# Gelu block stores moved from the GpSimd queue to the Sync queue, with initial credits for the gelu-store, gate-store and layer-norm semaphores

A Trainium2 kernel in raw Bass, reviewed for correctness before it was run.

## The reference

~~~python
import math
import jax, jax.numpy as jnp
from jax import lax
import numpy as np
D_MODEL = 1024
BATCH = 1
SEQ = 512
DEPTH = 2
DIFF_HEADS = 4
DIFF_QK_DIM = 32
DIFF_V_DIM = 64
MLA_HEADS = 6
MLA_Q_RANK = 256
MLA_KV_RANK = 128
MLA_NOPE_DIM = 64
MLA_ROPE_DIM = 32
MLA_V_DIM = 64
DIL_HEADS = 6
DIL_HEAD_DIM = 64
DIL_PAIRS = ((128, 1), (512, 4), (2048, 16))
BAND_BLOCK = 64
Q_BLOCK = 128
ROPE_THETA = 10000.0
A_QK_WIDTH = DIFF_HEADS * 2 * DIFF_QK_DIM
A_WIDTH = DIFF_HEADS * DIFF_V_DIM
B_WIDTH = MLA_HEADS * MLA_V_DIM
C_WIDTH = DIL_HEADS * DIL_HEAD_DIM
MIX_WIDTH = A_WIDTH + B_WIDTH + C_WIDTH
IN_WIDTH = 2 * A_QK_WIDTH + A_WIDTH + MLA_Q_RANK + MLA_KV_RANK + MLA_ROPE_DIM + 3 * C_WIDTH
PEER_HEADS = 8
PEER_N_KEYS = 128
PEER_N_EXPERTS = PEER_N_KEYS * PEER_N_KEYS
PEER_QUERY_DIM = 256
PEER_HALF_DIM = PEER_QUERY_DIM // 2
PEER_TOPK = 16
PEER_CHUNK = 128
DEEPNORM_ALPHA = (2 * DEPTH) ** 0.25
DEEPNORM_BETA = (8 * DEPTH) ** -0.25
LN_EPS = 1e-5
NEG_INF = -1e30
kernel_name = 'hybrid_diff_mla_dilated_peer_encoder'
def rms_norm(x, g):
    x32 = x.astype(jnp.float32)
    y = x32 * lax.rsqrt(jnp.mean(x32 * x32, axis=-1, keepdims=True) + LN_EPS)
    return (y * g.astype(jnp.float32)).astype(x.dtype)
def layer_norm(x, g, b):
    x32 = x.astype(jnp.float32)
    xc = x32 - jnp.mean(x32, axis=-1, keepdims=True)
    var = jnp.mean(xc * xc, axis=-1, keepdims=True)
    y = xc * lax.rsqrt(var + LN_EPS) * g.astype(jnp.float32) + b.astype(jnp.float32)
    return y.astype(x.dtype)
def rope(t, pos):
    half = t.shape[-1] // 2
    inv_freq = jnp.exp(-math.log(ROPE_THETA) * jnp.arange(half, dtype=jnp.float32) / half)
    ang = pos.astype(jnp.float32)[:, None] * inv_freq[None, :]
    cos, sin = jnp.cos(ang), jnp.sin(ang)
    t32 = t.astype(jnp.float32)
    t1, t2 = t32[..., :half], t32[..., half:]
    return jnp.concatenate([t1 * cos - t2 * sin, t2 * cos + t1 * sin], axis=-1).astype(t.dtype)
def to_heads(t, n_heads):
    b, s, _ = t.shape
    return t.reshape(b, s, n_heads, -1).transpose(0, 2, 1, 3)
def from_heads(t):
    b, h, s, d = t.shape
    return t.transpose(0, 2, 1, 3).reshape(b, s, h * d)
def dense_attention(q, k, v, scale):
    b, h, s, dk = q.shape
    nb = s // Q_BLOCK
    qb = q.reshape(b, h, nb, Q_BLOCK, dk).transpose(2, 0, 1, 3, 4)
    def block(qi):
        sc = jnp.einsum('bhqd,bhkd->bhqk', qi, k, preferred_element_type=jnp.float32) * scale
        p = jax.nn.softmax(sc, axis=-1)
        return jnp.einsum('bhqk,bhkd->bhqd', p.astype(v.dtype), v)
    o = lax.map(block, qb)
    return o.transpose(1, 2, 0, 3, 4).reshape(b, h, s, v.shape[-1])
def banded_attention(q, k, v, half, scale):
    lead = q.shape[:-2]
    length, dk = q.shape[-2], q.shape[-1]
    dv = v.shape[-1]
    nb = -(-length // BAND_BLOCK)
    lp = nb * BAND_BLOCK
    span = BAND_BLOCK + 2 * half
    pad_q = [(0, 0)] * (q.ndim - 2) + [(0, lp - length), (0, 0)]
    pad_kv = [(0, 0)] * (q.ndim - 2) + [(half, half + lp - length), (0, 0)]
    qb = jnp.pad(q, pad_q).reshape(*lead, nb, BAND_BLOCK, dk)
    starts = jnp.arange(nb) * BAND_BLOCK
    idx = starts[:, None] + jnp.arange(span)[None, :]
    kb = jnp.take(jnp.pad(k, pad_kv), idx, axis=-2)
    vb = jnp.take(jnp.pad(v, pad_kv), idx, axis=-2)
    sc = jnp.einsum('...nqd,...nkd->...nqk', qb, kb, preferred_element_type=jnp.float32) * scale
    t = jnp.arange(BAND_BLOCK)[:, None]
    j = jnp.arange(span)[None, :]
    in_band = jnp.abs(j - half - t) <= half
    key_pos = starts[:, None, None] + j[None] - half
    mask = in_band[None] & (key_pos >= 0) & (key_pos < length)
    sc = jnp.where(mask, sc, NEG_INF)
    lse = jax.nn.logsumexp(sc, axis=-1)
    p = jnp.exp(sc - lse[..., None])
    o = jnp.einsum('...nqk,...nkd->...nqd', p.astype(v.dtype), vb)
    o = o.reshape(*lead, lp, dv)[..., :length, :]
    lse = lse.reshape(*lead, lp)[..., :length]
    return o, lse
def to_strided(t, dil):
    b, h, s, d = t.shape
    return t.reshape(b, h, s // dil, dil, d).swapaxes(2, 3)
def diff_attention(q, k, v, lam, subln_g, lambda_init, pos):
    b, s, _ = q.shape
    q = rope(to_heads(q, 2 * DIFF_HEADS), pos).reshape(b, DIFF_HEADS, 2, s, DIFF_QK_DIM)
    k = rope(to_heads(k, 2 * DIFF_HEADS), pos).reshape(b, DIFF_HEADS, 2, s, DIFF_QK_DIM)
    v = to_heads(v, DIFF_HEADS)
    scale = DIFF_QK_DIM ** -0.5
    o1 = dense_attention(q[:, :, 0], k[:, :, 0], v, scale)
    o2 = dense_attention(q[:, :, 1], k[:, :, 1], v, scale)
    lam32 = lam.astype(jnp.float32)
    lam_full = (jnp.exp(jnp.sum(lam32[0] * lam32[1])) - jnp.exp(jnp.sum(lam32[2] * lam32[3]))
                + lambda_init)
    o = o1 - lam_full.astype(o1.dtype) * o2
    o = rms_norm(o, subln_g) * (1.0 - lambda_init)
    return from_heads(o)
def mla_attention(c_q, c_kv, k_rope, q_norm_g, kv_norm_g, w_uq, w_ukv, pos):
    b, s, _ = c_q.shape
    q = to_heads(rms_norm(c_q, q_norm_g) @ w_uq, MLA_HEADS)
    q = jnp.concatenate([q[..., :MLA_NOPE_DIM], rope(q[..., MLA_NOPE_DIM:], pos)], axis=-1)
    kv = to_heads(rms_norm(c_kv, kv_norm_g) @ w_ukv, MLA_HEADS)
    k_nope, v = kv[..., :MLA_NOPE_DIM], kv[..., MLA_NOPE_DIM:]
    k_pe = rope(k_rope[:, None], pos)
    k = jnp.concatenate([k_nope, jnp.broadcast_to(k_pe, (b, MLA_HEADS, s, MLA_ROPE_DIM))], axis=-1)
    o = dense_attention(q, k, v, (MLA_NOPE_DIM + MLA_ROPE_DIM) ** -0.5)
    return from_heads(o)
def dilated_attention(q, k, v, pos):
    b, s, _ = q.shape
    q = rope(to_heads(q, DIL_HEADS), pos)
    k = rope(to_heads(k, DIL_HEADS), pos)
    v = to_heads(v, DIL_HEADS)
    scale = DIL_HEAD_DIM ** -0.5
    outs, lses = [], []
    for window, dil in DIL_PAIRS:
        half = window // (2 * dil)
        o, lse = banded_attention(to_strided(q, dil), to_strided(k, dil), to_strided(v, dil), half, scale)
        outs.append(o.swapaxes(2, 3).reshape(b, DIL_HEADS, s, DIL_HEAD_DIM))
        lses.append(lse.swapaxes(2, 3).reshape(b, DIL_HEADS, s))
    wts = jax.nn.softmax(jnp.stack(lses), axis=0)
    o = jnp.einsum('pbhs,pbhsd->bhsd', wts.astype(v.dtype), jnp.stack(outs))
    return from_heads(o)
def peer_ffn(x, w_q, sub_keys, u, v):
    b, s, d = x.shape
    xt = x.reshape(-1, PEER_CHUNK, d)
    kk = PEER_TOPK
    def chunk(xc):
        c = xc.shape[0]
        q = (xc @ w_q).reshape(c, PEER_HEADS, 2, PEER_HALF_DIM)
        sc = jnp.einsum('chpd,hpnd->chpn', q, sub_keys, preferred_element_type=jnp.float32)
        top_s, top_i = lax.top_k(sc, kk)
        cand = top_s[:, :, 0, :, None] + top_s[:, :, 1, None, :]
        cand_s, cand_i = lax.top_k(cand.reshape(c, PEER_HEADS, kk * kk), kk)
        i1 = jnp.take_along_axis(top_i[:, :, 0], cand_i // kk, axis=-1)
        i2 = jnp.take_along_axis(top_i[:, :, 1], cand_i % kk, axis=-1)
        experts = i1 * PEER_N_KEYS + i2
        gates = jax.nn.softmax(cand_s, axis=-1)
        ue = jnp.take(u, experts, axis=0)
        ve = jnp.take(v, experts, axis=0)
        act = jax.nn.gelu(jnp.einsum('chkd,cd->chk', ue, xc), approximate=False)
        return jnp.einsum('chk,chkd->cd', gates.astype(xc.dtype) * act, ve)
    return lax.map(chunk, xt).reshape(b, s, d)
def setup_inputs(seed: int = 0) -> dict:
    key = jax.random.key(seed)
    ks = jax.random.split(key, 17)
    def nrm(k, shape, scale):
        return jax.random.normal(k, shape, jnp.float32) * scale
    L = DEPTH
    return {
        'x': nrm(ks[0], (BATCH, SEQ, D_MODEL), 1.0),
        'w_in': nrm(ks[1], (L, D_MODEL, IN_WIDTH), D_MODEL ** -0.5),
        'diff_lambda': nrm(ks[2], (L, 4, DIFF_QK_DIM), 0.1),
        'diff_subln_g': 1.0 + nrm(ks[3], (L, DIFF_V_DIM), 0.02),
        'mla_q_norm_g': 1.0 + nrm(ks[4], (L, MLA_Q_RANK), 0.02),
        'mla_kv_norm_g': 1.0 + nrm(ks[5], (L, MLA_KV_RANK), 0.02),
        'mla_w_uq': nrm(ks[6], (L, MLA_Q_RANK, MLA_HEADS * (MLA_NOPE_DIM + MLA_ROPE_DIM)), MLA_Q_RANK ** -0.5),
        'mla_w_ukv': nrm(ks[7], (L, MLA_KV_RANK, MLA_HEADS * (MLA_NOPE_DIM + MLA_V_DIM)), MLA_KV_RANK ** -0.5),
        'w_o': nrm(ks[8], (L, MIX_WIDTH, D_MODEL), MIX_WIDTH ** -0.5 * DEEPNORM_BETA),
        'ln1_g': 1.0 + nrm(ks[9], (L, D_MODEL), 0.02),
        'ln1_b': nrm(ks[10], (L, D_MODEL), 0.02),
        'peer_w_q': nrm(ks[11], (L, D_MODEL, PEER_HEADS * PEER_QUERY_DIM), D_MODEL ** -0.5),
        'peer_sub_keys': nrm(ks[12], (L, PEER_HEADS, 2, PEER_N_KEYS, PEER_HALF_DIM), PEER_HALF_DIM ** -0.5),
        'peer_u': nrm(ks[13], (L, PEER_N_EXPERTS, D_MODEL), D_MODEL ** -0.5),
        'peer_v': nrm(ks[14], (L, PEER_N_EXPERTS, D_MODEL), DEEPNORM_BETA),
        'ln2_g': 1.0 + nrm(ks[15], (L, D_MODEL), 0.02),
        'ln2_b': nrm(ks[16], (L, D_MODEL), 0.02),
    }
def reference(x, w_in, diff_lambda, diff_subln_g, mla_q_norm_g, mla_kv_norm_g, mla_w_uq, mla_w_ukv,
              w_o, ln1_g, ln1_b, peer_w_q, peer_sub_keys, peer_u, peer_v, ln2_g, ln2_b):
    pos = jnp.arange(x.shape[1], dtype=jnp.int32)
    sizes = (A_QK_WIDTH, A_QK_WIDTH, A_WIDTH, MLA_Q_RANK, MLA_KV_RANK, MLA_ROPE_DIM,
             C_WIDTH, C_WIDTH, C_WIDTH)
    cuts = np.cumsum(sizes)[:-1].tolist()
    for l in range(DEPTH):
        lambda_init = 0.8 - 0.6 * math.exp(-0.3 * (l + 1))
        h = x @ w_in[l]
        a_q, a_k, a_v, b_cq, b_ckv, b_kr, c_q, c_k, c_v = jnp.split(h, cuts, axis=-1)
        out_a = diff_attention(a_q, a_k, a_v, diff_lambda[l], diff_subln_g[l], lambda_init, pos)
        out_b = mla_attention(b_cq, b_ckv, b_kr, mla_q_norm_g[l], mla_kv_norm_g[l],
                              mla_w_uq[l], mla_w_ukv[l], pos)
        out_c = dilated_attention(c_q, c_k, c_v, pos)
        mix = jnp.concatenate([out_a, out_b, out_c], axis=-1) @ w_o[l]
        x = layer_norm(DEEPNORM_ALPHA * x + mix, ln1_g[l], ln1_b[l])
        ffn = peer_ffn(x, peer_w_q[l], peer_sub_keys[l], peer_u[l], peer_v[l])
        x = layer_norm(DEEPNORM_ALPHA * x + ffn, ln2_g[l], ln2_b[l])
    return x
_drawn_inputs = setup_inputs
def setup_inputs(seed=0):
    import zlib
    import numpy as np
    out = dict(_drawn_inputs(seed))
    spreads = {}
    factors = {'diff_subln_g': 2.941, 'mla_q_norm_g': 5.79, 'mla_kv_norm_g': 5.149}
    for name, (base, spread) in spreads.items():
        noise = np.random.default_rng([zlib.crc32(name.encode()), seed]).standard_normal(out[name].shape)
        drawn = base * np.exp(spread * noise) if base else spread * noise
        out[name] = __import__('jax').numpy.asarray(drawn.astype(out[name].dtype))
    for name, factor in factors.items():
        out[name] = (out[name] * factor).astype(out[name].dtype)
    return out
~~~

## The kernel before

This version passed the check below.

Parts that the change does not touch are left out, as marked.

~~~python
import math
from contextlib import ExitStack
import numpy as np
import concourse.bass as bass
from concourse import mybir
F32 = mybir.dt.float32
F32R = mybir.dt.float32r
U32 = mybir.dt.uint32
BF16 = mybir.dt.bfloat16
ALU = mybir.AluOpType
ACT = mybir.ActivationFunctionType
AX_X = mybir.AxisListType.X
ds = bass.ds
P = 128
L = 2
T = 512
D = 1024
TB = T // P
DC = D // P
AH, ADK, ADV = 4, 32, 64
BH, BNOPE, BROPE, BV = 6, 64, 32, 64
QR, KVR = 256, 128
CH, CDK = 6, 64
A_W, C_W = AH * ADV, CH * CDK
COL_AQ, COL_AK, COL_AV = 0, 256, 512
COL_CQ = 768
COL_CKV = COL_CQ + QR
COL_KR = COL_CKV + KVR
COL_C = COL_KR + BROPE
IN_W = COL_C + 3 * C_W
UQ_W = BH * (BNOPE + BROPE)
UKV_W = BH * (BNOPE + BV)
PH, NK, TOPK = 8, 128, 16
NEXP = NK * NK
ALPHA = (2 * L) ** 0.25
LN_EPS = 1e-5
IN_G, IN_N = 8, IN_W // 8
O_G, O_N = 4, D // 4
W_PER = IN_G + O_G
JA, JB, JC = 2 * AH, BH, CH
JOBS = JA + JB + JC
DK = BNOPE + BROPE
VD = 64
MAPS = JOBS * TB
QB = 2 * PH
EB = NEXP // P
ST_PER = QB + EB
UNITS = TB * PH
BLOCKS_TOPK = 2 * UNITS
WIN, WIN_T = 8, T // 8
BODY_T = 16
OH = 8
BODIES = WIN_T // BODY_T
assert IN_G * IN_N == IN_W and BLOCKS_TOPK + 2 * WIN * BODIES == EB
PRIME = 2
BIG = 1.0e30
NEG = -3.0e38
MASK_W = T + 3 * P
class Steps:
# ... lines 60 to 68 left out
    def wait_apart(self, waited):
        self.wait()
        self.eng.sem_inc(waited, 1)
def build(nc, a, out):
    ctx = ExitStack()
# ... lines 74 to 85 left out
    x_tok = keep.tile("x_tok", [P, TB, D], F32)
    t_hi = keep.tile("t_hi", [P, DC, T], F32R)
    t_lo = keep.tile("t_lo", [P, DC, T], F32R)
    ident = keep.tile("ident", [P, P], F32)
    iota = keep.tile("iota", [P, P], F32)
    zeros = keep.tile("zeros", [P, T], F32)
    zeros_bf = zeros[:].bitcast(BF16)
    neg_max = keep.tile("neg_max", [P, 2], F32)
    row_sum = keep.tile("row_sum", [P, 2, TB], F32)
    row_inv = keep.tile("row_inv", [P, 2, TB], F32)
    lat_sq = keep.tile("lat_sq", [P, 2, TB], F32)
    lat_rms = keep.tile("lat_rms", [P, 2, TB], F32)
    lat_inv = keep.tile("lat_inv", [P, 2, TB], F32)
    sub_sq = keep.tile("sub_sq", [P, TB * AH], F32)
    sub_rms = keep.tile("sub_rms", [P, TB * AH], F32)
    sub_inv = keep.tile("sub_inv", [P, TB * AH], F32)
    lam_dot = keep.tile("lam_dot", [P, 2], F32)
    lam_exp = keep.tile("lam_exp", [P, 2], F32)
    lam_neg = keep.tile("lam_neg", [P, 2], F32)
    bn = keep.tile("bn", [P, TB, 2, 6], F32)
    mean_var = keep.tile("mean_var", [P, TB, 2], F32)
    ln_dev = keep.tile("ln_dev", [P, TB], F32)
    ln_inv = keep.tile("ln_inv", [P, TB], F32)
    eps = keep.tile("eps", [P, 1], F32)
    att = Region(keep.end)
    w_raw = att.tile("w_raw", [P, 2, DC * IN_N], F32)
    h = att.tile("h", [P, TB, IN_W], F32)
    ln_rows = nc.alloc_sbuf_tensor_at("ln_rows", [P, 2, D], F32, offset=att.end)
    ln_rows_at = att.end
    q_b = att.tile("q_b", [P, TB, UQ_W], F32)
    kv_b = att.tile("kv_b", [P, TB, UKV_W], F32)
    o_all = att.tile("o_all", [P, TB, JOBS * VD], F32)
    w_uq = att.tile("w_uq", [P, 2, UQ_W], F32)
    w_ukv = att.tile("w_ukv", [P, UKV_W], F32)
    g_lat = att.tile("g_lat", [P, 4], F32)
    rope32 = att.tile("rope32", [P, 2, TB, 32], F32)
    rope64 = att.tile("rope64", [P, 2, TB, 64], F32)
    mask = att.tile("mask", [P, MASK_W], F32)
    lam_in = att.tile("lam_in", [P, 4, ADK], F32)
    sub_g = att.tile("sub_g", [P, ADV], F32)
    lam_c = att.tile("lam_c", [P, 2], F32)
    w_split = Region(att.end)
    w_hi = w_split.tile("w_hi", [P, 2, DC * IN_N], F32R)
    w_lo = w_split.tile("w_lo", [P, 2, DC * IN_N], F32R)
    hd = Region(att.end)
    lat_n = hd.tile("lat_n", [P, TB, QR + KVR], F32)
    lat_t = hd.tile("lat_t", [P, 3, T], F32)
    rq = hd.tile("rq", [P, 2, TB, 2, DK], F32)
    q_t = hd.tile("q_t", [P, 2, T], F32)
    k_t = hd.tile("k_t", [P, 2, T], F32)
    v_s = hd.tile("v_s", [P, 2, TB, VD], F32)
    sc_s = hd.tile("sc_s", [P, 2], F32)
    masked = hd.tile("masked", [P, 2, T], F32)
    probs = hd.tile("probs", [P, 2, T], F32)
    p_t = hd.tile("p_t", [P, 2, TB, P], F32)
    rt_a = lat_n[:].rearrange("p t d -> p (t d)")[:, 0:TB * 2 * 64].rearrange("p (t k d) -> p t k d", t=TB, k=2)
    rt_b = lat_n[:].rearrange("p t d -> p (t d)")[:, TB * 2 * 64:TB * 4 * 64].rearrange("p (t k d) -> p t k d", t=TB, k=2)
    kpe = hd.tile("kpe", [P, TB, BROPE], F32)
# ... lines 144 to 146 left out
    st_raw = pr.tile("st_raw", [P, 2, DC * P], F32)
    st_hi = pr.tile("st_hi", [P, 2, DC, P], F32R)
    st_lo = pr.tile("st_lo", [P, 2, DC, P], F32R)
    h_out = pr.tile("h_out", [P, 2, T], F32)
    shared = pr.end
    keys = pr.tile("keys", [P, QB, NK], F32)
    k_hi = pr.tile("k_hi", [P, QB, NK], F32R)
    k_lo = pr.tile("k_lo", [P, QB, NK], F32R)
    pq_hi = pr.tile("pq_hi", [P, 2, T], F32R)
    pq_lo = pr.tile("pq_lo", [P, 2, T], F32R)
    scores = pr.tile("scores", [P, UNITS, 2, NK], F32)
    tk = Region(pr.end)
    opt16 = tk.tile("opt16", [P, 2, TOPK, TOPK], BF16)
    wk = tk.tile("wk", [P, 2, NK], F32)
    wk2 = tk.tile("wk2", [P, 2, NK], F32)
    v16 = tk.tile("v16", [P, 2, TOPK], F32)
    x16 = tk.tile("x16", [P, 2, TOPK], U32)
    x16f = tk.tile("x16f", [P, 2, TOPK], F32)
    cand = tk.tile("cand", [P, TOPK, TOPK], F32)
    cand2 = tk.tile("cand2", [P, TOPK * TOPK], F32)
    c16 = tk.tile("c16", [P, TOPK], F32)
    ci = tk.tile("ci", [P, TOPK], U32)
    cab = tk.tile("cab", [P, 2, TOPK], U32)
    cabf = tk.tile("cabf", [P, 2, TOPK], BF16)
    eq = tk.tile("eq", [P, 2, TOPK, TOPK], F32)
    c_all = tk.tile("c_all", [P, UNITS, TOPK], F32)
    i_all = tk.tile("i_all", [P, 2, UNITS * TOPK], F32)
    e_all = tk.tile("e_all", [P, UNITS, TOPK], F32)
    c_top = tk.tile("c_top", [P, UNITS], F32)
    z_all = tk.tile("z_all", [P, 2, UNITS], F32)
    ga = Region(shared)
    g_stage = ga.tile("g_stage", [P, 2, NK, WIN_T], F32)
    gb = Region(max(tk.end, ga.end))
    i_t = gb.tile("i_t", [P, 2, T], F32)
    g_hi = gb.tile("g_hi", [P, T], F32R)
    g_lo = gb.tile("g_lo", [P, T], F32R)
    oh = gb.tile("oh", [P, OH, 3, P], F32R)
    vp = Region(keep.end)
    v_raw = vp.tile("v_raw", [P, 2, D], F32)
    v_hi = vp.tile("v_hi", [P, 2, D], F32R)
    v_lo = vp.tile("v_lo", [P, 2, D], F32R)
    g_in = vp.tile("g_in", [P, 2, T], F32)
    h_in = vp.tile("h_in", [P, 2, T], F32)
    w_f = vp.tile("w_f", [P, 2, T], F32)
    wt_hi = vp.tile("wt_hi", [P, 2, T], F32R)
    wt_lo = vp.tile("wt_lo", [P, 2, T], F32R)
    assert vp.end <= ln_rows_at
    ps = ctx.enter_context(nc.psum_tensor("ps", [P, 8, 512], F32))
    gates_d = nc.dram_tensor("gates_d", [EB, P, T], F32, kind="Internal").ap()
    gelu_d = nc.dram_tensor("gelu_d", [EB, P, T], F32, kind="Internal").ap()
    def sem(name):
        return ctx.enter_context(nc.semaphore(name))
# ... lines 199 to 205 left out
    s_gh = [sem(f"s_gh{s}") for s in range(2)]
    s_hst = [sem(f"s_hst{s}") for s in range(2)]
    s_gst = [sem(f"s_gst{s}") for s in range(2)]
    s_out = sem("s_out")
    tr_ps, tr_hi, tr_lo = sem("tr_ps"), sem("tr_hi"), sem("tr_lo")
# ... lines 211 to 215 left out
        "rope_done", "qk_tr", "q_ev", "k_ev", "s_ps", "s_min", "s_exp", "pt_ps", "pt_dve", "pt_act", "pv_done",
        "o_ev"))
    sub_ss, sub_sd, mix_ready = sem("sub_ss"), sem("sub_sd"), sem("mix_ready")
    lam_s, lam_e = sem("lam_s"), sem("lam_e")
    ln_var, ln_sd, ln_done = sem("ln_var"), sem("ln_sd"), sem("ln_done")
    keys_hi, keys_lo = sem("keys_hi"), sem("keys_lo")
    st_h, st_l, st_used = sem("st_h"), sem("st_l"), sem("st_used")
    pq_h, pq_l, sc_ps, sc_ev = sem("pq_h"), sem("pq_l"), sem("sc_ps"), sem("sc_ev")
    gelu_done = sem("gelu_done")
    topk_done, gate_sub, gate_exp, gate_ready, sel_tr, sel_act, sel_dve = (sem(n) for n in (
        "topk_done", "gate_sub", "gate_exp", "gate_ready", "sel_tr", "sel_act", "sel_dve"))
    oh_ready, g_tok, g_ev = sem("oh_ready"), sem("g_tok"), sem("g_ev")
    v_h, v_l, wt_f, wt_h, wt_l, v_used = (sem(n) for n in ("v_h", "v_l", "wt_f", "wt_h", "wt_l", "v_used"))
    ffn_done = sem("ffn_done")
    waited = sem("waited")
    dve_step, pool_step = sem("dve_step"), sem("pool_step")
    block = ctx.enter_context(nc.Block())
    @block.sync
    def _(sp):
        for dst, src in ((x_tok[:], a["x"]), (ident[:], a["ident"]), (iota[:], a["iota"])):
            sp.dma_start(dst, src).then_inc(s_x, 16)
        with sp.Fori(0, L) as l:
            sp.wait_ge(ln_done, 2 * TB * l)
            for dst, src in (
                (w_uq[:], a["mla_w_uq"][l]), (w_ukv[:], a["mla_w_ukv"][l]), (g_lat[:], a["g_lat"][l]),
                (lam_in[:], a["diff_lambda"][l].partition_broadcast(P)),
                (sub_g[:], a["diff_subln_g"][l].partition_broadcast(P)),
                (lam_c[:], a["lam_c"][l].partition_broadcast(P)),
                (rope32[:], a["rope32"]), (rope64[:], a["rope64"]), (mask[:], a["mask"]),
            ):
                sp.dma_start(dst, src).then_inc(s_lay, 16)
            def w_load(n, s, src):
                sp.wait_ge(wc_lo, W_PER * l + n + 1)
                sp.dma_start(w_raw[:, s, 0:src.shape[1]], src).then_inc(s_wraw[s], 16)
            with sp.Fori(0, IN_G // 2) as i:
                for s in range(2):
                    w_load(2 * i + s, s, a["w_in"][l, 2 * i + s])
            for k in range(O_G):
                w_load(IN_G + k, k % 2, a["w_o"][l, k])
                if k == 1:
                    sp.wait_ge(rope_done, JOBS * (l + 1))
                    sp.dma_start(ln_rows[:], a["ln1"][l].partition_broadcast(P)).then_inc(s_ln, 16)
            sp.wait_ge(pj_res, O_G * TB * (l + 1))
            sp.dma_start(keys[:], a["peer_keys"][l]).then_inc(s_keys, 16)
            def st_load(n, s, src):
                sp.wait_ge(st_l, ST_PER * l + n + 1)
                sp.dma_start(st_raw[:, s], src).then_inc(s_straw[s], 16)
            with sp.Fori(0, QB // 2) as i:
                for s in range(2):
                    st_load(2 * i + s, s, a["peer_w_q"][l, 2 * i + s])
            with sp.Fori(0, EB // 2) as i:
                for s in range(2):
                    st_load(QB + 2 * i + s, s, a["peer_u"][l, 2 * i + s])
            for s in range(2):
                sp.wait_ge(s_hst[s], 16 * (EB // 2) * (l + 1))
                sp.sem_inc(waited, 1)
                sp.wait_ge(s_gst[s], 16 * (WIN // 2) * (l + 1))
                sp.sem_inc(waited, 1)
            sp.wait_ge(st_used, ST_PER * (l + 1) + PRIME)
            sp.dma_start(ln_rows[:], a["ln2"][l].partition_broadcast(P)).then_inc(s_ln, 16)
            with sp.Fori(0, EB // 2) as i:
                for s in range(2):
                    b = 2 * i + s
                    sp.wait_ge(v_l, EB * l + b + 1)
                    sp.dma_start(v_raw[:, s], a["peer_v"][l, b]).then_inc(s_vraw[s], 16)
                    sp.wait_ge(wt_f, EB * l + b + 1)
                    sp.dma_start(g_in[:, s], gates_d[b]).then_inc(s_gh[s], 16)
                    sp.dma_start(h_in[:, s], gelu_d[b]).then_inc(s_gh[s], 16)
        sp.wait_ge(ln_done, 2 * TB * L)
        sp.dma_start(out, x_tok[:]).then_inc(s_out, 16)
        sp.wait_ge(s_out, 16)
    @block.gpsimd
    def _(pool):
        step = Steps(pool, pool_step)
        n_a, n_b, n_c = 5, 8, 5
        per = 2 + n_a * JA + 4 + n_b * JB + 2 + n_c * JC
        with pool.Fori(0, L) as l:
            pool.wait_ge(lat_qev, TB * (l + 1))
            pool.wait_ge(lat_kev, TB * (l + 1))
            pool.wait_ge(s_lay, 16 * 9 * (l + 1))
            at = per * l
            step.at(at)
            pool.sem_inc(waited, 1)
            for s in range(2):
                step.done(nc.gpsimd.memset(rq[:, s, :, :, ADK:DK], 0.0))
            step.wait_apart(waited)
            at = at + 2
            def slot_free(j):
                pool.wait_ge(qk_tr, JOBS * l + j + 1)
                pool.wait_ge(q_ev, JOBS * l + j + 1)
                pool.wait_ge(pv_done, JOBS * l + j + 1)
            def rotate(dst, src, first, second, table, w):
                nk = dst.shape[2]
# ... lines 309 to 321 left out
            def finish(s, dk, v_src):
                step.done(nc.gpsimd.memset(sc_s[:, s:s + 1], -dk ** -0.5))
                step.wait_apart(waited)
                nc.gpsimd.tensor_copy(v_s[:, s], v_src).then_inc(rope_done, 1)
            with pool.Fori(0, AH) as i:
                for s in range(2):
                    j = 2 * i + s
# ... lines 329 to 338 left out
            at = at + 4
            with pool.Fori(0, JB // 2) as i:
                for s in range(2):
                    j = 2 * i + s
# ... lines 343 to 348 left out
                           qv[:, :, :, ds(q0 + BNOPE + BROPE // 2, BROPE // 2)], rope32, BROPE)
                    step.done(nc.gpsimd.tensor_copy(rq[:, s, :, 0, 0:BNOPE], q_b[:, :, ds(q0, BNOPE)]))
                    step.done(nc.gpsimd.tensor_copy(rq[:, s, :, 1, 0:BNOPE], kv_b[:, :, ds(kv0, BNOPE)]))
                    step.done(nc.gpsimd.tensor_copy(rq[:, s, :, 1, BNOPE:DK], kpe[:]))
                    finish(s, DK, kv_b[:, :, ds(kv0 + BNOPE, BV)])
                    assert step.n == n_b
            at = at + n_b * JB
            step.at(at)
            pool.wait_ge(qk_tr, JOBS * l + JA + JB + PRIME)
            pool.sem_inc(waited, 1)
            for s in range(2):
                step.done(nc.gpsimd.memset(rq[:, s, :, :, CDK:DK], 0.0))
            step.wait_apart(waited)
            at = at + 2
            with pool.Fori(0, JC // 2) as i:
                for s in range(2):
                    j = 2 * i + s
                    step.at(at + n_c * j)
                    slot_free(j + JA + JB)
                    rotate_pair(s, COL_C, C_W, j, CDK, rope64)
                    finish(s, CDK, h[:, :, ds(j * CDK + COL_C + 2 * C_W, CDK)])
                    assert step.n == n_c
            with pool.Fori(0, EB // 2) as i:
                for s in range(2):
                    b = 2 * i + s
                    pool.wait_ge(gelu_done, EB * l + b + 1 + PRIME)
                    pool.dma_start(gelu_d[b], h_out[:, s]).then_inc(s_hst[s], 16)
    @block.scalar
    def _(act):
        act.sem_inc(q_ev, PRIME)
        act.sem_inc(s_exp, PRIME)
        act.sem_inc(pj_act, 2 * PRIME)
        act.sem_inc(gelu_done, PRIME)
        act.sem_inc(sc_ev, PRIME)
        act.sem_inc(g_ev, 4)
        act.wait_ge(eps_set, 1)
        with act.Fori(0, L) as l:
            def round_chunks(u):
                for c in range(DC):
                    act.wait_ge(tr_ps, DC * (3 * l + u) + c + 1)
                    nc.scalar.copy(t_hi[:, c], ps[:, c]).then_inc(tr_hi, 1)
            def round_group(n, s, size):
                act.wait_ge(s_wraw[s], 16 * (W_PER // 2 * l + (n - s) // 2 + 1))
                act.wait_ge(pj_ps, TB * (W_PER * l + n + 1))
                nc.scalar.copy(w_hi[:, s, 0:size], w_raw[:, s, 0:size]).then_inc(wc_hi, 1)
            def keep_h(n, s):
                for tb in range(TB // 2):
                    act.wait_ge(pj_ps, (W_PER * l + n) * TB + tb + 1 + PRIME * TB)
                    nc.scalar.copy(h[:, tb, ds(n * IN_N, IN_N)], ps[:, TB * s + tb, 0:IN_N]).then_inc(pj_act, 1)
            round_chunks(0)
            round_group(0, 0, DC * IN_N)
            with act.Fori(0, IN_G // 2 - 1) as i:
                round_group(2 * i + 1, 1, DC * IN_N)
                keep_h(2 * i, 0)
                round_group(2 * i + 2, 0, DC * IN_N)
                keep_h(2 * i + 1, 1)
            round_group(IN_G - 1, 1, DC * IN_N)
            keep_h(IN_G - 2, 0)
# ... lines 407 to 454 left out
                round_group(IN_G + k, k % 2, DC * O_N)
            def deviation(u):
                act.wait_ge(ln_var, 2 * l + u + 1)
                nc.scalar.activation(ln_dev[:], mean_var[:, :, 1], ACT.Sqrt, bias=eps[:]).then_inc(ln_sd, 1)
            deviation(0)
            act.wait_ge(s_keys, 16 * (l + 1))
            nc.scalar.copy(k_hi[:], keys[:]).then_inc(keys_hi, 1)
            round_chunks(2)
            def round_block(m, s):
                act.wait_ge(s_straw[s], (ST_PER // 2 * l + m + 1) * 16)
                act.wait_ge(st_used, ST_PER * l + 2 * m + s + 1)
                nc.scalar.copy(st_hi[:, s].rearrange("p c f -> p (c f)"), st_raw[:, s]).then_inc(st_h, 1)
            def round_query(f, s):
                act.wait_ge(st_used, ST_PER * l + f + 1 + PRIME)
                nc.scalar.copy(pq_hi[:, s], ps[:, s]).then_inc(pq_h, 1)
            def keep_scores(f, s):
                act.wait_ge(sc_ps, QB * l + f + 1)
                dst = scores[:].rearrange("p (t h) k n -> p t (h k) n", t=TB)[:, :, ds(f, 1), :]
                nc.scalar.copy(dst, ps[:, 2 + s].rearrange("p (t o n) -> p t o n", t=TB, o=1)).then_inc(sc_ev, 1)
            def gelu(m, s):
                b = 2 * m + s
                act.wait_ge(st_used, ST_PER * l + QB + b + 1 + PRIME)
                act.wait_ge(s_hst[s], (EB // 2 * l + m) * 16)
                nc.scalar.activation(h_out[:, s], ps[:, s], ACT.Gelu).then_inc(gelu_done, 1)
            round_block(0, 0)
            with act.Fori(0, QB // 2) as i:
                round_block(i, 1)
                round_query(2 * i, 0)
                round_block(i + 1, 0)
                round_query(2 * i + 1, 1)
                keep_scores(2 * i, 0)
                keep_scores(2 * i + 1, 1)
            with act.Fori(0, UNITS) as i:
                round_block(i + QB // 2, 1)
                gelu(i, 0)
                round_block(i + QB // 2 + 1, 0)
                gelu(i, 1)
            act.wait_ge(gate_sub, l + 1)
            nc.scalar.activation(e_all[:], c_all[:], ACT.Exp).then_inc(gate_exp, 1)
            for k in range(2):
                act.wait_ge(sel_tr, 3 * l + k + 1)
                nc.scalar.copy(i_t[:, k], ps[:, 5 + k]).then_inc(sel_act, 1)
            act.wait_ge(sel_tr, 3 * l + 3)
            nc.scalar.copy(g_hi[:], ps[:, 7]).then_inc(sel_act, 1)
            def keep_gates(sw, q, body):
                for g in range(BODY_T // 4):
                    act.wait_ge(g_tok, T * l + BODY_T * body + 4 * (g + 1) + OH)
                    nc.scalar.copy(g_stage[:, sw, :, ds(q * BODY_T + 4 * g, 4)],
                                   ps[:, 2 + g].rearrange("p (t n) -> p n t", t=4)).then_inc(g_ev, 1)
            def spread(w2, sw, q, last=False):
                body = (2 * w2 + sw) * BODIES + q
                m = body + UNITS
                round_block(m + QB // 2, 1)
                gelu(m, 0)
                if not last:
                    round_block(m + QB // 2 + 1, 0)
                gelu(m, 1)
                keep_gates(sw, q, body)
            def store_window(w2, sw):
                w = 2 * w2 + sw
                act.wait_ge(g_ev, T // 4 * l + WIN_T // 4 * (w + 1) + 4)
                act.dma_start(gates_d[:, :, ds(w * WIN_T, WIN_T)].rearrange("n p t -> p n t"),
                              g_stage[:, sw]).then_inc(s_gst[sw], 16)
            with act.Fori(0, WIN // 2 - 1) as w2:
                for sw in range(2):
                    act.wait_ge(s_gst[sw], (WIN // 2 * l + w2) * 16)
                    with act.Fori(0, BODIES) as q:
                        spread(w2, sw, q)
                    store_window(w2, sw)
            for sw in range(2):
                w2 = WIN // 2 - 1
                act.wait_ge(s_gst[sw], (WIN // 2 * l + w2) * 16)
                with act.Fori(0, BODIES - sw) as q:
                    spread(w2, sw, q)
                if sw:
                    spread(w2, sw, BODIES - 1, last=True)
                store_window(w2, sw)
            with act.Fori(0, EB // 2) as i:
                for s in range(2):
                    b = 2 * i + s
                    act.wait_ge(s_vraw[s], (EB // 2 * l + i + 1) * 16)
                    act.wait_ge(v_used, EB * l + b + 1)
                    nc.scalar.copy(v_hi[:, s], v_raw[:, s]).then_inc(v_h, 1)
                    act.wait_ge(wt_f, EB * l + b + 1 + PRIME)
                    nc.scalar.copy(wt_hi[:, s], w_f[:, s]).then_inc(wt_h, 1)
            deviation(1)
    @block.vector
    def _(dve):
        step = Steps(dve, dve_step)
        dve.sem_inc(wc_lo, PRIME)
        dve.sem_inc(pj_dve, 2 * PRIME)
        dve.sem_inc(k_ev, PRIME)
        dve.sem_inc(s_min, PRIME)
        dve.sem_inc(o_ev, PRIME)
        dve.sem_inc(st_l, PRIME)
        dve.sem_inc(v_l, PRIME)
        dve.sem_inc(wt_f, PRIME)
        nc.vector.memset(eps[:], LN_EPS).then_inc(eps_set, 1)
        nc.vector.memset(zeros[:], 0.0).then_inc(eps_set, 1)
        n_pre, n_sub, n_ln, n_unit, n_gate = 4, 4, 2 + TB, 25, 4
        per = n_pre + JOBS + n_sub + 2 * n_ln + 1 + UNITS * n_unit + n_gate
        with dve.Fori(0, L) as l:
            at = per * l
            def rest_chunks(u):
                for c in range(DC):
                    dve.wait_ge(tr_hi, DC * (3 * l + u) + c + 1)
                    nc.vector.tensor_tensor(t_lo[:, c], ps[:, c], t_hi[:, c].bitcast(F32),
                                            ALU.subtract).then_inc(tr_lo, 1)
            def rest_group(n, s, size):
                dve.wait_ge(wc_hi, W_PER * l + n + 1)
                nc.vector.tensor_tensor(w_lo[:, s, 0:size], w_raw[:, s, 0:size], w_hi[:, s, 0:size].bitcast(F32),
                                        ALU.subtract).then_inc(wc_lo, 1)
            def keep_h(n, s):
                for tb in range(TB // 2, TB):
                    dve.wait_ge(pj_ps, (W_PER * l + n) * TB + tb + 1 + PRIME * TB)
                    nc.vector.tensor_copy(h[:, tb, ds(n * IN_N, IN_N)], ps[:, TB * s + tb, 0:IN_N]).then_inc(pj_dve, 1)
            rest_chunks(0)
            rest_group(0, 0, DC * IN_N)
            with dve.Fori(0, IN_G // 2 - 1) as i:
                rest_group(2 * i + 1, 1, DC * IN_N)
# ... lines 575 to 619 left out
            def score(j, qb, dilated):
# ... lines 621 to 623 left out
                dve.wait_ge(s_ps, MAPS * l + n + 1)
                dve.sem_inc(waited, 1)
                nc.vector.tensor_tensor_reduce(out=masked[:, qb % 2], in0=ps[:, qb % 2], in1=table, scale=1.0,
                                               scalar=-NEG, op0=ALU.add, op1=ALU.min,
# ... lines 628 to 703 left out
            def layer_norm(u, at):
# ... lines 705 to 721 left out
                for tb in range(TB):
# ... lines 723 to 725 left out
                    nc.vector.scalar_tensor_tensor(out=xs, in0=xs, scalar=ln_inv[:, tb:tb + 1], in1=ln_rows[:, 1],
                                                   op0=ALU.mult, op1=ALU.add).then_inc(ln_done, 1)
                assert step.n == n_ln
            dve.wait_ge(pj_res, O_G * TB * (l + 1))
# ... lines 730 to 739 left out
            def rest_query(f, s):
                dve.wait_ge(pq_h, QB * l + f + 1)
                nc.vector.tensor_tensor(pq_lo[:, s], ps[:, s], pq_hi[:, s].bitcast(F32), ALU.subtract).then_inc(pq_l, 1)
            step.at(at)
# ... lines 744 to 746 left out
            rest_block(0, 0)
            with dve.Fori(0, QB // 2) as i:
                rest_block(2 * i + 1, 1)
                rest_query(2 * i, 0)
                rest_block(2 * i + 2, 0)
                rest_query(2 * i + 1, 1)
            dve.wait_ge(sc_ev, QB * (l + 1) + PRIME)
            dve.sem_inc(waited, 1)
            def top16(values, spare, src, idx):
                step.done(nc.vector.max(values[:, 0:8], src))
# ... lines 757 to 763 left out
            with dve.Fori(0, UNITS) as i:
                n = 2 * i + QB
                rest_block(n + 1, 1)
                step.at(at + n_unit * i)
# ... lines 768 to 817 left out
            at = at + n_gate
            def spread(w2, sw, q, last=False):
                body = (2 * w2 + sw) * BODIES + q
                n = 2 * (body + UNITS) + QB
                for half in range(2):
                    if half == 0:
# ... lines 824 to 826 left out
                    for k in range(BODY_T // 2):
# ... lines 828 to 832 left out
                        nc.vector.tensor_scalar(oh[:, k, 2], iota[:], i_t[:, 0, ds(t, 1)],
                                                g_lo[:, ds(t, 1)].bitcast(F32), ALU.is_equal,
                                                ALU.mult).then_inc(oh_ready, 1)
            with dve.Fori(0, WIN // 2 - 1) as w2:
                for sw in range(2):
                    with dve.Fori(0, BODIES) as q:
                        spread(w2, sw, q)
            for sw in range(2):
                with dve.Fori(0, BODIES - sw) as q:
                    spread(WIN // 2 - 1, sw, q)
            spread(WIN // 2 - 1, 1, BODIES - 1, last=True)
            with dve.Fori(0, EB // 2) as i:
                for s in range(2):
                    b = 2 * i + s
                    dve.wait_ge(s_gh[s], (EB // 2 * l + i + 1) * 32)
                    nc.vector.tensor_tensor(w_f[:, s], g_in[:, s], h_in[:, s], ALU.mult).then_inc(wt_f, 1)
                    dve.wait_ge(v_h, EB * l + b + 1)
                    nc.vector.tensor_tensor(v_lo[:, s], v_raw[:, s], v_hi[:, s].bitcast(F32),
                                            ALU.subtract).then_inc(v_l, 1)
                    dve.wait_ge(wt_h, EB * l + b + 1)
                    nc.vector.tensor_tensor(wt_lo[:, s], w_f[:, s], wt_hi[:, s].bitcast(F32),
                                            ALU.subtract).then_inc(wt_l, 1)
            dve.wait_ge(v_used, EB * (l + 1) + PRIME)
            for tb in range(TB):
                xs = x_tok[:, tb]
# ... lines 858 to 864 left out
    def _(pe):
        pe.sem_inc(pj_ps, PRIME * TB)
        pe.sem_inc(qk_tr, PRIME)
        pe.sem_inc(pt_ps, PRIME)
        pe.sem_inc(pv_done, PRIME)
        pe.sem_inc(st_used, PRIME)
        pe.sem_inc(v_used, PRIME)
        pe.sem_inc(g_tok, OH)
        pe.wait_ge(s_x, 3 * 16)
        pe.wait_ge(eps_set, 2)
        def product(dst, lhs, rhs, first, last):
            nc.tensor.matmul(dst, lhs[0], rhs[0], start=first, stop=False)
            nc.tensor.matmul(dst, lhs[0], rhs[1], start=False, stop=False)
            return nc.tensor.matmul(dst, lhs[1], rhs[0], start=False, stop=last)
        with pe.Fori(0, L) as l:
            def turn(src):
                for c in range(DC):
                    for tb in range(TB):
                        last = nc.tensor.transpose(ps[:, c, tb * P:(tb + 1) * P], src[:, tb, c * P:(c + 1) * P],
                                                   ident[:])
                    last.then_inc(tr_ps, 1)
            def group(n, s, width):
                pe.wait_ge(wc_lo, W_PER * l + n + 1 + PRIME)
                for tb in range(TB):
                    rows = slice(tb * P, (tb + 1) * P)
                    for c in range(DC):
                        cols = slice(c * width, (c + 1) * width)
                        last = product(ps[:, TB * s + tb, 0:width], (t_hi[:, c, rows], t_lo[:, c, rows]),
                                       (w_hi[:, s, cols], w_lo[:, s, cols]), c == 0, c == DC - 1)
                    last.then_inc(pj_ps, 1)
            pe.wait_ge(ln_done, 2 * TB * l)
            turn(x_tok)
            pe.wait_ge(tr_lo, DC * 3 * l + DC)
            pe.sem_inc(waited, 1)
            with pe.Fori(0, IN_G // 2) as i:
                for s in range(2):
                    n = 2 * i + s
                    pe.wait_ge(pj_act, 2 * (IN_G * l + n + 1))
                    pe.wait_ge(pj_dve, 2 * (IN_G * l + n + 1))
                    group(n, s, IN_N)
            pe.wait_ge(lat_ready, l + 1)
            for k in range(3):
                for tb in range(TB):
                    last = nc.tensor.transpose(ps[:, k, tb * P:(tb + 1) * P], lat_n[:, tb, k * P:(k + 1) * P], ident[:])
                last.then_inc(lat_tr, 1)
            pe.wait_ge(s_lay, 16 * 9 * (l + 1))
            pe.wait_ge(lat_ev, 3 * (l + 1))
            for tb in range(TB):
                bank = 4 * ((tb + 1) % 2)
                rows = slice(tb * P, (tb + 1) * P)
                if tb >= 2:
                    pe.wait_ge(lat_qev, TB * l + tb - 1)
                    pe.wait_ge(lat_kev, TB * l + tb - 1)
# ... lines 918 to 971 left out
                turn_p(j, 2)
                values(j, s, 1)
                if ahead:
                    score(j + 1, 1 - s, 1)
                turn_p(j, 3)
                values(j, s, 2)
                values(j, s, 3)
            turn_qk(0, 0)
            score(0, 0, 0)
            score(0, 0, 1)
            with pe.Fori(0, JOBS // 2 - 1) as i:
                job(2 * i, 0, True)
                job(2 * i + 1, 1, True)
            job(JOBS - 2, 0, True)
            job(JOBS - 1, 1, False)
            pe.wait_ge(mix_ready, l + 1)
            turn(o_all[:, :, A_W:A_W + D])
            pe.wait_ge(tr_lo, DC * 3 * l + 2 * DC)
            for k in range(O_G):
                if k >= 2:
                    pe.wait_ge(pj_res, TB * (O_G * l + k - 1))
                group(IN_G + k, k % 2, O_N)
            pe.wait_ge(ln_done, 2 * TB * l + TB)
            turn(x_tok)
            pe.wait_ge(tr_lo, DC * 3 * l + 3 * DC)
            pe.wait_ge(keys_lo, l + 1)
            pe.sem_inc(waited, 1)
            def stationary(n, s, dst):
                pe.wait_ge(st_l, ST_PER * l + n + 1 + PRIME)
                for c in range(DC):
                    last = product(dst, (st_hi[:, s, c], st_lo[:, s, c]), (t_hi[:, c], t_lo[:, c]), c == 0,
                                   c == DC - 1)
                last.then_inc(st_used, 1)
            def key_scores(f, s):
                pe.wait_ge(pq_l, QB * l + f + 1)
                pe.wait_ge(sc_ev, QB * l + f + 1)
                for tb in range(TB):
                    rows = slice(tb * P, (tb + 1) * P)
                    last = product(ps[:, 2 + s, tb * NK:(tb + 1) * NK], (pq_hi[:, s, rows], pq_lo[:, s, rows]),
                                   (k_hi[:, ds(f, 1)].rearrange("p o n -> p (o n)"),
                                    k_lo[:, ds(f, 1)].rearrange("p o n -> p (o n)")), True, True)
                last.then_inc(sc_ps, 1)
            with pe.Fori(0, QB // 2) as i:
                for s in range(2):
                    stationary(2 * i + s, s, ps[:, s])
                for s in range(2):
                    key_scores(2 * i + s, s)
            def experts(m, s):
                pe.wait_ge(gelu_done, EB * l + 2 * m + s + 1)
                stationary(2 * m + s + QB, s, ps[:, s])
            with pe.Fori(0, UNITS) as i:
                for s in range(2):
# ... lines 1024 to 1030 left out
            def spread(body):
                for half in range(2):
                    experts(body + UNITS, half)
                    for k in range(BODY_T // 2):
# ... lines 1035 to 1040 left out
                        nc.tensor.matmul(dst, oh[:, k, 0], oh[:, k, 2], start=False, stop=True).then_inc(g_tok, 1)
            with pe.Fori(0, WIN * BODIES) as body:
                spread(body)
            pe.wait_ge(gelu_done, EB * (l + 1) + PRIME)
            pe.wait_ge(g_ev, T // 4 * (l + 1) + 4)
            for bank in range(8):
                nc.tensor.matmul(ps[:, bank], zeros_bf[:, 0:P], zeros_bf[:, 0:T], start=True, stop=True,
                                 skip_group_check=True)
            with pe.Fori(0, EB // 2) as i:
                for s in range(2):
                    b = 2 * i + s
                    pe.wait_ge(v_l, EB * l + b + 1 + PRIME)
                    pe.wait_ge(wt_l, EB * l + b + 1)
                    for tb in range(TB):
                        rows = slice(tb * P, (tb + 1) * P)
# ... lines 1056 to 1074 left out
def kernel(**inputs):
# ... lines 1076 to 1084 left out
    arrays = {
        "x": x["x"].reshape(TB, P, D).transpose(1, 0, 2),
        "ident": np.eye(P, dtype=np.float32),
        "iota": np.tile(np.arange(P, dtype=np.float32), (P, 1)),
# ... lines 1089 to 1094 left out
        "ln1": np.stack([x["ln1_g"], x["ln1_b"]], 1), "ln2": np.stack([x["ln2_g"], x["ln2_b"]], 1),
        "peer_w_q": columns(x["peer_w_q"], QB),
        "peer_keys": x["peer_sub_keys"].transpose(0, 4, 1, 2, 3).reshape(L, P, QB, NK),
        "peer_u": x["peer_u"].reshape(L, EB, P, DC, P).transpose(0, 1, 4, 3, 2).reshape(L, EB, P, DC * P),
        "peer_v": x["peer_v"].reshape(L, EB, P, D),
    }
    nc = bacc.Bacc("TRN2", target_bir_lowering=False, num_devices=1)
    arrays = {f"in_{k}": np.ascontiguousarray(v) for k, v in arrays.items()}
    aps = {k[3:]: nc.dram_tensor(k, v.shape, mybir.dt.from_np(v.dtype), kind="ExternalInput").ap()
           for k, v in arrays.items()}
    out = nc.dram_tensor("out_tokens", (TB, P, D), F32, kind="ExternalOutput").ap()
# ... lines 1106 to 1109 left out
~~~

## The change

The change takes the stores of `h_out` to `gelu_d` off the GpSimd queue and issues them from the Sync queue, interleaved with the `peer_u` loads. Loads run one pair of blocks ahead of the stores, so the expert pipeline stays fed. It also gives `s_hst`, `s_gst` and `ln_done` a starting credit, as the other ring semaphores already have. Every wait on them then asks for a positive count, and each threshold is raised by that credit.

~~~diff
--- before.py
+++ after.py
@@ -234,9 +234,9 @@
     def _(sp):
         for dst, src in ((x_tok[:], a["x"]), (ident[:], a["ident"]), (iota[:], a["iota"])):
             sp.dma_start(dst, src).then_inc(s_x, 16)
         with sp.Fori(0, L) as l:
-            sp.wait_ge(ln_done, 2 * TB * l)
+            sp.wait_ge(ln_done, 2 * TB * l + PRIME)
             for dst, src in (
                 (w_uq[:], a["mla_w_uq"][l]), (w_ukv[:], a["mla_w_ukv"][l]), (g_lat[:], a["g_lat"][l]),
                 (lam_in[:], a["diff_lambda"][l].partition_broadcast(P)),
                 (sub_g[:], a["diff_subln_g"][l].partition_broadcast(P)),
@@ -262,15 +262,24 @@
                 sp.dma_start(st_raw[:, s], src).then_inc(s_straw[s], 16)
             with sp.Fori(0, QB // 2) as i:
                 for s in range(2):
                     st_load(2 * i + s, s, a["peer_w_q"][l, 2 * i + s])
-            with sp.Fori(0, EB // 2) as i:
-                for s in range(2):
-                    st_load(QB + 2 * i + s, s, a["peer_u"][l, 2 * i + s])
+            def gelu_store(i, s):
+                sp.wait_ge(gelu_done, EB * l + 2 * i + s + 1 + PRIME)
+                sp.dma_start(gelu_d[2 * i + s], h_out[:, s]).then_inc(s_hst[s], 16)
             for s in range(2):
-                sp.wait_ge(s_hst[s], 16 * (EB // 2) * (l + 1))
+                st_load(QB + s, s, a["peer_u"][l, s])
+            with sp.Fori(0, EB // 2 - 1) as i:
+                for s in range(2):
+                    st_load(QB + 2 * i + 2 + s, s, a["peer_u"][l, 2 * i + 2 + s])
+                for s in range(2):
+                    gelu_store(i, s)
+            for s in range(2):
+                gelu_store(EB // 2 - 1, s)
+            for s in range(2):
+                sp.wait_ge(s_hst[s], 16 * (EB // 2 * (l + 1) + 1))
                 sp.sem_inc(waited, 1)
-                sp.wait_ge(s_gst[s], 16 * (WIN // 2) * (l + 1))
+                sp.wait_ge(s_gst[s], 16 * (WIN // 2 * (l + 1) + 1))
                 sp.sem_inc(waited, 1)
             sp.wait_ge(st_used, ST_PER * (l + 1) + PRIME)
             sp.dma_start(ln_rows[:], a["ln2"][l].partition_broadcast(P)).then_inc(s_ln, 16)
             with sp.Fori(0, EB // 2) as i:
@@ -280,9 +289,9 @@
                     sp.dma_start(v_raw[:, s], a["peer_v"][l, b]).then_inc(s_vraw[s], 16)
                     sp.wait_ge(wt_f, EB * l + b + 1)
                     sp.dma_start(g_in[:, s], gates_d[b]).then_inc(s_gh[s], 16)
                     sp.dma_start(h_in[:, s], gelu_d[b]).then_inc(s_gh[s], 16)
-        sp.wait_ge(ln_done, 2 * TB * L)
+        sp.wait_ge(ln_done, 2 * TB * L + PRIME)
         sp.dma_start(out, x_tok[:]).then_inc(s_out, 16)
         sp.wait_ge(s_out, 16)
     @block.gpsimd
     def _(pool):
@@ -367,21 +376,19 @@
                     slot_free(j + JA + JB)
                     rotate_pair(s, COL_C, C_W, j, CDK, rope64)
                     finish(s, CDK, h[:, :, ds(j * CDK + COL_C + 2 * C_W, CDK)])
                     assert step.n == n_c
-            with pool.Fori(0, EB // 2) as i:
-                for s in range(2):
-                    b = 2 * i + s
-                    pool.wait_ge(gelu_done, EB * l + b + 1 + PRIME)
-                    pool.dma_start(gelu_d[b], h_out[:, s]).then_inc(s_hst[s], 16)
     @block.scalar
     def _(act):
         act.sem_inc(q_ev, PRIME)
         act.sem_inc(s_exp, PRIME)
         act.sem_inc(pj_act, 2 * PRIME)
         act.sem_inc(gelu_done, PRIME)
         act.sem_inc(sc_ev, PRIME)
         act.sem_inc(g_ev, 4)
+        for s in range(2):
+            act.sem_inc(s_gst[s], 16)
+            act.sem_inc(s_hst[s], 16)
         act.wait_ge(eps_set, 1)
         with act.Fori(0, L) as l:
             def round_chunks(u):
                 for c in range(DC):
@@ -473,9 +480,9 @@
                 nc.scalar.copy(dst, ps[:, 2 + s].rearrange("p (t o n) -> p t o n", t=TB, o=1)).then_inc(sc_ev, 1)
             def gelu(m, s):
                 b = 2 * m + s
                 act.wait_ge(st_used, ST_PER * l + QB + b + 1 + PRIME)
-                act.wait_ge(s_hst[s], (EB // 2 * l + m) * 16)
+                act.wait_ge(s_hst[s], (EB // 2 * l + m + 1) * 16)
                 nc.scalar.activation(h_out[:, s], ps[:, s], ACT.Gelu).then_inc(gelu_done, 1)
             round_block(0, 0)
             with act.Fori(0, QB // 2) as i:
                 round_block(i, 1)
@@ -516,15 +523,15 @@
                 act.dma_start(gates_d[:, :, ds(w * WIN_T, WIN_T)].rearrange("n p t -> p n t"),
                               g_stage[:, sw]).then_inc(s_gst[sw], 16)
             with act.Fori(0, WIN // 2 - 1) as w2:
                 for sw in range(2):
-                    act.wait_ge(s_gst[sw], (WIN // 2 * l + w2) * 16)
+                    act.wait_ge(s_gst[sw], (WIN // 2 * l + w2 + 1) * 16)
                     with act.Fori(0, BODIES) as q:
                         spread(w2, sw, q)
                     store_window(w2, sw)
             for sw in range(2):
                 w2 = WIN // 2 - 1
-                act.wait_ge(s_gst[sw], (WIN // 2 * l + w2) * 16)
+                act.wait_ge(s_gst[sw], (WIN // 2 * l + w2 + 1) * 16)
                 with act.Fori(0, BODIES - sw) as q:
                     spread(w2, sw, q)
                 if sw:
                     spread(w2, sw, BODIES - 1, last=True)
@@ -548,8 +555,9 @@
         dve.sem_inc(o_ev, PRIME)
         dve.sem_inc(st_l, PRIME)
         dve.sem_inc(v_l, PRIME)
         dve.sem_inc(wt_f, PRIME)
+        dve.sem_inc(ln_done, PRIME)
         nc.vector.memset(eps[:], LN_EPS).then_inc(eps_set, 1)
         nc.vector.memset(zeros[:], 0.0).then_inc(eps_set, 1)
         n_pre, n_sub, n_ln, n_unit, n_gate = 4, 4, 2 + TB, 25, 4
         per = n_pre + JOBS + n_sub + 2 * n_ln + 1 + UNITS * n_unit + n_gate
@@ -891,9 +899,9 @@
                         cols = slice(c * width, (c + 1) * width)
                         last = product(ps[:, TB * s + tb, 0:width], (t_hi[:, c, rows], t_lo[:, c, rows]),
                                        (w_hi[:, s, cols], w_lo[:, s, cols]), c == 0, c == DC - 1)
                     last.then_inc(pj_ps, 1)
-            pe.wait_ge(ln_done, 2 * TB * l)
+            pe.wait_ge(ln_done, 2 * TB * l + PRIME)
             turn(x_tok)
             pe.wait_ge(tr_lo, DC * 3 * l + DC)
             pe.sem_inc(waited, 1)
             with pe.Fori(0, IN_G // 2) as i:
@@ -990,9 +998,9 @@
             for k in range(O_G):
                 if k >= 2:
                     pe.wait_ge(pj_res, TB * (O_G * l + k - 1))
                 group(IN_G + k, k % 2, O_N)
-            pe.wait_ge(ln_done, 2 * TB * l + TB)
+            pe.wait_ge(ln_done, 2 * TB * l + TB + PRIME)
             turn(x_tok)
             pe.wait_ge(tr_lo, DC * 3 * l + 3 * DC)
             pe.wait_ge(keys_lo, l + 1)
             pe.sem_inc(waited, 1)
~~~

## The check

The check is the build for the chip, then a run in the instruction-level simulator with its race detector on. The run must end, and the outputs must be finite and agree with the reference within bounds. The ways it can end:

A. it passes
B. a data race: two accesses to the same memory (SBUF, PSUM or DRAM) that nothing orders, a PSUM bank conflict among them
C. a semaphore race: a wait that different increments can meet, or an increment or clear that is not ordered with a wait and can change what the wait sees
D. deadlock or hang: instructions wait on each other for ever, whether the build finds the cycle, the simulator stops, or the run times out
E. NaN or inf turns up in an output or on the way
F. wrong values: finite, but they differ from the reference by more than the check allows
G. a read of memory that was never written or still holds another tile's data, or an access out of bounds
H. the build refuses the kernel: no space, an operand or instruction that the hardware rules do not allow, or a check of the builder such as low-precision accumulation
I. the chip stops the program with an error

## The review, before the run

**Deadlock on the Sync queue.** This is the main risk, because Sync can now block on `gelu_done` while it still owes loads.

- Sync trip i issues loads QB+2i+2 and QB+2i+3, then stores gelu blocks 2i and 2i+1.
- `gelu(i,0)` on ScalarE follows `round_block(i+QB//2, 1)`, which is block QB+2i+1. That block was loaded in Sync trip i-1, or in the preamble for i=0.
- `gelu(i,1)` follows `round_block(i+QB//2+1, 0)`, which is block QB+2i+2. It is loaded in the same Sync trip, ahead of both stores.
- Load QB+2i+2 waits `st_l` >= QB+2i+3. With the credit of 2 this means that the rest of block QB+2i is done, which VectorE does in its previous unit or body.
- Load QB+2i+3 needs the rest of QB+2i+1, whose rounding precedes `gelu(i,0)`. No cycle forms.
- `gelu(m,s)` waits for store m-1 on its slot. Sync reaches that store before it can block on loads QB+2m+2 and QB+2m+3.
- At the top-k to spread boundary, Sync may wait on load QB+67 until VectorE starts body 32. Stores 62 and 63 are already issued and block QB+65 is already loaded, so ScalarE proceeds.

**Trip counts.** The preamble loads blocks 0 and 1, and 63 trips load 2 to 127, giving 128 loads. Stores are 63·2+2 = 128. The `last=True` body skips a rounding for which there is no load, as before.

**`s_hst`.** There is one credit of 16, then 64 stores per slot per layer.
- `gelu` waits (64l+m+1)·16, which is the credit plus every store before m. For l=1, m=0 this is 65·16, exact.
- Sync's final wait is 16·(64(l+1)+1), so 1040 and then 2064. Both are exact.
- The ScalarE credit and the Sync DMA increments are ordered. The first store waits `gelu_done` >= 3, and that third count comes from a gelu issued after the `s_hst` credits.
- Only one store per slot is in flight, since the next gelu on that slot waits for the previous store.

**`s_gst`.** The credit and the gate stores both come from ScalarE in program order. There are four stores per slot per layer. Waits of (4l+w2+1)·16 and 16·(4(l+1)+1) match.

**`ln_done`.** It gets 2 from the credit and 8 per layer, all from VectorE. The visible waits, 8l+2, 8l+4+2 and 8L+2, are all raised consistently. Omitted code could hold an unshifted wait, but `x_tok` readers are PE, Sync and VectorE itself, and their visible waits are covered.

**Buffers.**
- `h_out[:, s]`: written by gelu, read by the store after `gelu_done` >= 128l+b+3, and rewritten only after `s_hst`. Safe.
- `gelu_d`: read back after both final `s_hst` waits. The layer 1 rewrite follows layer 0's reads through `s_gh`, VectorE, `ln_done` and the later gelu. Safe.
- `v_raw`, `g_in` and `h_in` reuse the expert region only after the `s_hst`, `s_gst` and `st_used` waits.

**GpSimd running ahead.** It no longer waits for gelu in layer 0. Its layer 1 entry waits `lat_qev`, `lat_kev` and `s_lay`, which need the layer 1 projection and so everything earlier. Its `rq` memset therefore cannot touch live memory.

**Rules of the machine.** The new stores are plain fp32 copies with no cast or accumulate, so the Sync queue may issue them. `[P, T]` is far below the descriptor limit. Shapes, PSUM banks and arithmetic are unchanged.

**Least trust.** The credits on DMA semaphores, `act.sem_inc(s_gst[s], 16)` and `act.sem_inc(s_hst[s], 16)`, deserve the least trust. The Trainium skill's page "DMA: Bandwidth & Descriptors" advises a dedicated semaphore that is 0 at first DMA use. Here the value starts at 16. The credit is a whole completion, it precedes every DMA, and every threshold includes it, so counts stay unambiguous. A build check or the race detector might still object.

Chances: A 90%, B 2%, C 3%, D 2%, E 0.3%, F 0.5%, G 0.4%, H 1.5%, I 0.3%.

Forecast: A

## The result

The version passed the check.

## Which parts matter

Each of these was run through the same check:

- the change without its part at lines 266 to 284 (from `with sp.Fori(0, EB // 2) as i:`) of the kernel before: deadlocked ("DeadlockException: Deadlock detected! / simulate(): machine quiescent with 7 timeline(s) still parked — deadlock: /   core 0 I-1486: parked on SemWait { wait: SyncWait { sync_type: semaphore, id: 113, ant_name: Some("s_hst0"), wait_mode: sem_ge_reg, wait_value: None, wait_reg: Some("Activation_tmp_1483") }, receive_overhead_ns: 8 }")
- the change without its part at lines 371 to 384 (from `with pool.Fori(0, EB // 2) as i:`) of the kernel before: deadlocked ("DeadlockException: Deadlock detected! / simulate(): machine quiescent with 7 timeline(s) still parked — deadlock: /   core 0 I-1565: parked on SemWait { wait: SyncWait { sync_type: semaphore, id: 113, ant_name: Some("s_hst0"), wait_mode: sem_ge_reg, wait_value: None, wait_reg: Some("Activation_tmp_1562") }, receive_overhead_ns: 8 }")
- the change without its part at lines 477 to 520 (from `act.wait_ge(s_hst[s], (EB // 2 * l + m) * 16)`) of the kernel before: failed with a data race ("RaceCondition: Single-core race (core 0) / WRITE(h_out_103) without proper synchronization with prior op READ(h_out_103) that updates s_hst0 to 32, but this WRITE only waited on s_hst0 >= 0. The prior op is SDMA packets on HWDGE queue of SP (qSPDynamicHW) engines 0,1,2,3,4,5,6,7,8,9,10,11,12,13,14,15 (#46 on engine 0). / Prior Instruction I-386 :  SP DMACopy out=[dt.float32@gelu_d_set:R[SP_tmp_384][[512, 128], [1, 512]], R64[SP_bcreg1_lo:SP_bcreg1_hi]] in=[dt.float32@h_out_103_set:[[1024, 128], [1, 512]], R64[SP_bcreg1_lo:SP_bcreg1_hi]] queue=qSPDynamicH")

## Why

**Reuse of `h_out`.** `gelu` writes `h_out[:, s]`, and Sync's store then reads it.
- The store follows the write through `sp.wait_ge(gelu_done, EB * l + 2 * i + s + 1 + PRIME)`.
- The next write on that slot follows the store through `act.wait_ge(s_hst[s], (EB // 2 * l + m + 1) * 16)`.
- In layer 0, `gelu(0, 0)` needs 16, which is the credit alone. `gelu(1, 0)` needs 32, which is the credit plus the first store.

The run that left out the raised threshold decides this. There `gelu(1, 0)` asks for 16, which the credit already meets. The tool reports a WRITE of `h_out_103` against a READ "that updates s_hst0 to 32". By count that read is slot 0's first store. The message says the write waited only on ">= 0", where the line gives 16 for m = 1. What that 0 stands for is not settled, but both values are below 32.

**The credit itself.** `act.sem_inc(s_hst[s], 16)` must come with the raised waits. The second run kept GpSimd's stores and also dropped these credits.
- In code order, `gelu(0, 0)` on ScalarE first waits `s_hst[0]` >= 16 and only then raises `gelu_done`.
- Sync's first `gelu_store`, and GpSimd's old store, first wait `gelu_done` >= 3 and only then raise `s_hst[0]`.
- `gelu_done` holds its credit of 2 and `s_hst[0]` holds 0, so each side waits for the other. The tool shows ScalarE's wait parked on `s_hst0`.

This run stops before any store is issued. It therefore says nothing about two engines storing the same block.

**A producer for every wait.** The first run kept Sync's old loop, which only loads, while GpSimd's stores were already gone. By count, `gelu(0, 0)` passes on the credit and `gelu(1, 0)` waits for 32. After that credit, no instruction left in the program raises `s_hst[0]`. This is a missing producer, not a cycle, and the park on `s_hst0` fits it.

**Order inside Sync's trip.** Sync now blocks on `gelu_done` while it still owes loads, so loads must lead.
- ScalarE runs `round_block(i + QB // 2 + 1, 0)` before `gelu(i, 1)`, and that rounding needs load QB+2i+2.
- The trip issues `st_load(QB + 2 * i + 2 + s, ...)` before its two stores.
- Load QB+2 waits `st_l` >= 19, which is the credit of 2 plus the rests of blocks 0 to 16. Load QB+3 needs the rest of block QB+1. That block is rounded before `gelu(0, 0)`, so neither load waits for a store of its own trip.

With the stores put first, Sync would stand at `gelu_store(0, 1)` on `gelu_done` >= 4, ahead of load QB+2. ScalarE would stand at `round_block(9, 0)` needing that load, ahead of `gelu(0, 1)`. That would be a cycle (not run).

**Drain before reuse.** Each slot carries 63 + 1 = 64 stores per layer. The final wait `16 * (EB // 2 * (l + 1) + 1)` is 1040 and then 2064, exactly the last store. For `s_gst`, four stores per layer give 80 and 144. Without the added 1, the wait would pass one store early. `gates_d` could then be read, and its source buffer overwritten, while that store is in flight (not run).

**`ln_done`.** VectorE adds 2 once, and the shown waits on PE and Sync gained `PRIME`. An unshifted `2 * TB * l + TB` would pass after two real increments, and PE could transpose rows of `x_tok` not yet normalised (not run).

**Not settled.** No run shown isolates the `ln_done` credit, the `s_gst` waits or the order inside the trip. The third run also left the `s_gst` wait of ScalarE's window loop unraised, but its message is about `h_out`. The first run also reverted the last `ln_done` wait, but it stopped earlier.

## On a chip

The Trainium skill's page "DMA: Bandwidth & Descriptors" says a DMA semaphore must be 0 at first DMA use, while here `s_hst` and `s_gst` stand at 16 before their first store. The simulator accepted this, and nothing shown tells how a chip treats it. Whether moving the stores from GpSimd to Sync changes the time on a chip is likewise not shown.

## The review in hindsight

The forecast was right. The deciding steps were the trip-by-trip count for Sync, where load QB+2i+2 comes "ahead of both stores", and the line that `gelu` waits for "the credit plus every store before m". The race and the two deadlocks from the partial versions all turn on the `s_hst` counts that the review worked out.

It also closed the ordering of the credit against the DMA increments with a concrete number, `gelu_done` >= 3, rather than by trust. Its reserve about a non-zero DMA semaphore was fair, and for the build and the simulator the result closes it.

One small slip: "until VectorE starts body 32" does not match the code's numbering. Block QB+65, whose rest load QB+67 waits for, is rounded in body 0 of the spread, where `body + UNITS` is 32. The argument is unaffected.

## What to carry to other kernels

When a semaphore gets a starting credit that is not meant to let any wait pass sooner, list every wait on it and raise each by the credit. A credit that stands for free slots is different: here PE's wait on `gelu_done` in `experts` is left unraised on purpose. In the runs here a credit without the raised wait gave a race on the reused buffer, and a raised wait without the credit gave a deadlock. On a DMA's semaphore a credit also goes against the rule quoted under On a chip, and the simulator's pass does not settle that. When a transfer moves to another engine's queue, check that exactly one queue still issues it and raises its semaphore, then walk that queue in order to see whether it now blocks ahead of work the other side needs.
